# Rework of the per-pair score matmuls for the selected and window attention branches

A Trainium2 kernel in Tile, reviewed for correctness before it was run.

## The reference

~~~python
import math
import jax, jax.numpy as jnp
from jax import lax
import numpy as np
D_MODEL = 1024
BATCH = 1
SEQ = 256
DEPTH = 1
MEM_LEN = 256
HEAD_DIM = 64
N_HEADS = D_MODEL // HEAD_DIM
N_KV_GROUPS = 4
HEADS_PER_GROUP = N_HEADS // N_KV_GROUPS
CMP_BLOCK = 32
CMP_STRIDE = 16
SEL_BLOCK = 64
SEL_TOP_N = 16
WINDOW = 512
Q_BLOCK = 128
SEL_Q_CHUNK = 16
CONV_CH = D_MODEL
CONV_WIDTH = 31
X_HEADS = 4
X_HEAD_DIM = D_MODEL // X_HEADS
D_FF = int(math.ceil(8 * D_MODEL / 3 / 256)) * 256
REL_BUCKETS = 32
REL_MAX_DIST = 128
EPS = 1e-6
SPLIT_SIZES = (
    2 * CONV_CH,
    N_HEADS * HEAD_DIM,
    N_KV_GROUPS * HEAD_DIM,
    N_KV_GROUPS * HEAD_DIM,
    N_KV_GROUPS * HEAD_DIM,
    N_KV_GROUPS * HEAD_DIM,
    N_KV_GROUPS * HEAD_DIM,
    N_KV_GROUPS * HEAD_DIM,
    3 * N_HEADS,
    D_MODEL,
    D_MODEL,
)
N_IN = sum(SPLIT_SIZES)
SPLIT_POINTS = tuple(int(v) for v in np.cumsum(SPLIT_SIZES)[:-1])
kernel_name = "hybrid_conformer_nsa_block"
def rms_norm(x, g):
    xf = x.astype(jnp.float32)
    y = xf * lax.rsqrt(jnp.mean(xf * xf, axis=-1, keepdims=True) + EPS)
    return (y * g.astype(jnp.float32)).astype(x.dtype)
def layer_norm(x, g, b):
    xf = x.astype(jnp.float32)
    mu = jnp.mean(xf, axis=-1, keepdims=True)
    xc = xf - mu
    y = xc * lax.rsqrt(jnp.mean(xc * xc, axis=-1, keepdims=True) + EPS)
    return (y * g.astype(jnp.float32) + b.astype(jnp.float32)).astype(x.dtype)
def t5_bucket(dist):
    n = jnp.maximum(dist, 0)
    max_exact = REL_BUCKETS // 2
    nf = jnp.maximum(n, 1).astype(jnp.float32)
    large = max_exact + (jnp.log(nf / max_exact) / math.log(REL_MAX_DIST / max_exact)
                         * (REL_BUCKETS - max_exact)).astype(jnp.int32)
    large = jnp.minimum(large, REL_BUCKETS - 1)
    return jnp.where(n < max_exact, n, large)
def masked_softmax(s, mask):
    s = jnp.where(mask, s, -1e30)
    m = jnp.max(s, axis=-1, keepdims=True)
    p = jnp.where(mask, jnp.exp(s - m), 0.0)
    return p / jnp.maximum(jnp.sum(p, axis=-1, keepdims=True), 1e-30)
def conv_module(u, dw_w, dw_b, ln_g, ln_b, pw_w):
    a, gt = jnp.split(u, 2, axis=-1)
    v = a * jax.nn.sigmoid(gt)
    v = lax.conv_general_dilated(
        v, dw_w[:, None, :], window_strides=(1,),
        padding=((CONV_WIDTH - 1, 0),),
        dimension_numbers=("NWC", "WIO", "NWC"),
        feature_group_count=CONV_CH) + dw_b
    v = jax.nn.silu(layer_norm(v, ln_g, ln_b))
    return v @ pw_w
def compress_blocks(blocks, pos, w1, w2):
    z = blocks + pos[None, None, :, None, :]
    z = jnp.einsum("bnlgd,lde->bnge", z, w1)
    return jax.nn.silu(z) @ w2
def nsa_attention(q, kc, vc, ks, vs, kw, vw, gate_logits, cmp_pos, cmp_w1, cmp_w2, rel_bias):
    B, S = q.shape[0], q.shape[1]
    G, R, Dh = N_KV_GROUPS, HEADS_PER_GROUP, HEAD_DIM
    scale = 1.0 / math.sqrt(Dh)
    qg = q.reshape(B, S, G, R, Dh)
    t = jnp.arange(S)
    n_cmp = (S - CMP_BLOCK) // CMP_STRIDE + 1
    cidx = np.arange(n_cmp)[:, None] * CMP_STRIDE + np.arange(CMP_BLOCK)[None, :]
    k_cmp = compress_blocks(kc[:, cidx], cmp_pos[0], cmp_w1[0], cmp_w2[0])
    v_cmp = compress_blocks(vc[:, cidx], cmp_pos[1], cmp_w1[1], cmp_w2[1])
    c_end = jnp.arange(n_cmp) * CMP_STRIDE + CMP_BLOCK - 1
    dist_c = t[:, None] - c_end[None, :]
    bias_c = rel_bias[t5_bucket(dist_c)].reshape(S, n_cmp, G, R).transpose(2, 3, 0, 1)
    s_c = jnp.einsum("bsgrd,bngd->bgrsn", qg, k_cmp).astype(jnp.float32) * scale + bias_c
    p_cmp = masked_softmax(s_c, dist_c >= 0)
    o_cmp = jnp.einsum("bgrsn,bngd->bsgrd", p_cmp.astype(v_cmp.dtype), v_cmp)
    n_sel = S // SEL_BLOCK
    top_n = min(SEL_TOP_N, n_sel)
    jj = np.arange(n_cmp)[:, None] * CMP_STRIDE
    mm0 = np.arange(n_sel)[None, :] * SEL_BLOCK
    overlap = ((jj < mm0 + SEL_BLOCK) & (jj + CMP_BLOCK > mm0)).astype(np.float32)
    imp = jnp.einsum("bgrsn,nm->bsgm", p_cmp, jnp.asarray(overlap))
    blk_t = (t // SEL_BLOCK)[:, None]
    mm = jnp.arange(n_sel)[None, :]
    forced = (mm == 0) | (mm == blk_t) | (mm == blk_t - 1)
    valid = mm <= blk_t
    score = jnp.where(forced[None, :, None, :], jnp.inf,
                      jnp.where(valid[None, :, None, :], imp, -jnp.inf))
    _, sel_idx = lax.top_k(score, top_n)
    ksg = ks.reshape(B, n_sel, SEL_BLOCK, G, Dh).transpose(0, 3, 1, 2, 4)
    vsg = vs.reshape(B, n_sel, SEL_BLOCK, G, Dh).transpose(0, 3, 1, 2, 4)
    bias_g = rel_bias.reshape(REL_BUCKETS, G, R)
    nc = S // SEL_Q_CHUNK
    q_ch = qg.reshape(B, nc, SEL_Q_CHUNK, G, R, Dh).swapaxes(0, 1)
    i_ch = sel_idx.reshape(B, nc, SEL_Q_CHUNK, G, top_n).swapaxes(0, 1)
    starts = jnp.arange(nc) * SEL_Q_CHUNK
    b_ix = jnp.arange(B)[:, None, None, None]
    g_ix = jnp.arange(G)[None, None, :, None]
    n_keys = top_n * SEL_BLOCK
    def sel_chunk(args):
        qc, ic, st = args
        kg = ksg[b_ix, g_ix, ic].reshape(B, SEL_Q_CHUNK, G, n_keys, Dh)
        vg = vsg[b_ix, g_ix, ic].reshape(B, SEL_Q_CHUNK, G, n_keys, Dh)
        kpos = (ic[..., None] * SEL_BLOCK + jnp.arange(SEL_BLOCK)).reshape(B, SEL_Q_CHUNK, G, n_keys)
        tq = st + jnp.arange(SEL_Q_CHUNK)
        dist = tq[None, :, None, None] - kpos
        bias = bias_g[t5_bucket(dist), g_ix]
        s = jnp.einsum("bqgrd,bqgkd->bqgrk", qc, kg).astype(jnp.float32) * scale \
            + bias.swapaxes(-1, -2)
        p = masked_softmax(s, (dist >= 0)[:, :, :, None, :])
        return jnp.einsum("bqgrk,bqgkd->bqgrd", p.astype(vg.dtype), vg)
    o_slc = lax.map(sel_chunk, (q_ch, i_ch, starts)).swapaxes(0, 1).reshape(B, S, G, R, Dh)
    nq = S // Q_BLOCK
    kwp = jnp.pad(kw, ((0, 0), (WINDOW, 0), (0, 0), (0, 0)))
    vwp = jnp.pad(vw, ((0, 0), (WINDOW, 0), (0, 0), (0, 0)))
    q_bl = qg.reshape(B, nq, Q_BLOCK, G, R, Dh).swapaxes(0, 1)
    def win_block(args):
        qb, i = args
        start = i * Q_BLOCK
        kb = lax.dynamic_slice_in_dim(kwp, start, Q_BLOCK + WINDOW, axis=1)
        vb = lax.dynamic_slice_in_dim(vwp, start, Q_BLOCK + WINDOW, axis=1)
        tq = start + jnp.arange(Q_BLOCK)
        kpos = start - WINDOW + jnp.arange(Q_BLOCK + WINDOW)
        dist = tq[:, None] - kpos[None, :]
        mask = (dist >= 0) & (dist < WINDOW) & (kpos[None, :] >= 0)
        bias = rel_bias[t5_bucket(dist)].reshape(Q_BLOCK, Q_BLOCK + WINDOW, G, R).transpose(2, 3, 0, 1)
        s = jnp.einsum("bqgrd,bkgd->bgrqk", qb, kb).astype(jnp.float32) * scale + bias
        p = masked_softmax(s, mask)
        return jnp.einsum("bgrqk,bkgd->bqgrd", p.astype(vb.dtype), vb)
    o_win = lax.map(win_block, (q_bl, jnp.arange(nq))).swapaxes(0, 1).reshape(B, S, G, R, Dh)
    g = jax.nn.sigmoid(gate_logits).reshape(B, S, 3, G, R, 1)
    o = g[:, :, 0] * o_cmp + g[:, :, 1] * o_slc + g[:, :, 2] * o_win
    return o.reshape(B, S, N_HEADS * HEAD_DIM)
def hybrid_mixer(h, w_in, conv_dw_w, conv_dw_b, conv_ln_g, conv_ln_b, conv_pw_w,
                 cmp_pos, cmp_w1, cmp_w2, w_out, rel_bias):
    B, S = h.shape[0], h.shape[1]
    (u_conv, q, kc, vc, ks, vs, kw, vw, g_nsa_heads, g_conv, g_attn) = jnp.split(
        h @ w_in, SPLIT_POINTS, axis=-1)
    kv_shape = (B, S, N_KV_GROUPS, HEAD_DIM)
    conv_out = conv_module(u_conv, conv_dw_w, conv_dw_b, conv_ln_g, conv_ln_b, conv_pw_w)
    nsa_out = nsa_attention(
        q.reshape(B, S, N_HEADS, HEAD_DIM),
        kc.reshape(kv_shape), vc.reshape(kv_shape), ks.reshape(kv_shape),
        vs.reshape(kv_shape), kw.reshape(kv_shape), vw.reshape(kv_shape),
        g_nsa_heads.reshape(B, S, 3, N_HEADS), cmp_pos, cmp_w1, cmp_w2, rel_bias)
    y = jax.nn.sigmoid(g_conv) * conv_out + jax.nn.sigmoid(g_attn) * nsa_out
    return y @ w_out
def cross_attention(h, mem, wq, wkv, wo):
    B, S = h.shape[0], h.shape[1]
    M = mem.shape[1]
    q = (h @ wq).reshape(B, S, X_HEADS, X_HEAD_DIM)
    k, v = jnp.split(mem @ wkv, 2, axis=-1)
    k = k.reshape(B, M, X_HEADS, X_HEAD_DIM)
    v = v.reshape(B, M, X_HEADS, X_HEAD_DIM)
    s = jnp.einsum("bshd,bmhd->bhsm", q, k).astype(jnp.float32) / math.sqrt(X_HEAD_DIM)
    p = jax.nn.softmax(s, axis=-1).astype(v.dtype)
    o = jnp.einsum("bhsm,bmhd->bshd", p, v).reshape(B, S, X_HEADS * X_HEAD_DIM)
    return o @ wo
def swiglu(h, w_in, w_out):
    a, b = jnp.split(h @ w_in, 2, axis=-1)
    return (jax.nn.silu(a) * b) @ w_out
def setup_inputs(seed: int = 0) -> dict:
    key = jax.random.key(seed)
    ks = jax.random.split(key, 24)
    f32 = jnp.float32
    def nrm(k, shape, scale):
        return jax.random.normal(k, shape, f32) * scale
    def gain(k, shape):
        return 1.0 + 0.02 * jax.random.normal(k, shape, f32)
    return {
        "x": jax.random.normal(ks[0], (BATCH, SEQ, D_MODEL), f32),
        "mem": jax.random.normal(ks[1], (BATCH, MEM_LEN, D_MODEL), f32),
        "norm_mix_g": gain(ks[2], (DEPTH, D_MODEL)),
        "w_in": nrm(ks[3], (DEPTH, D_MODEL, N_IN), D_MODEL ** -0.5),
        "conv_dw_w": nrm(ks[4], (DEPTH, CONV_WIDTH, CONV_CH), CONV_WIDTH ** -0.5),
        "conv_dw_b": nrm(ks[5], (DEPTH, CONV_CH), 0.02),
        "conv_ln_g": gain(ks[6], (DEPTH, CONV_CH)),
        "conv_ln_b": nrm(ks[7], (DEPTH, CONV_CH), 0.02),
        "conv_pw_w": nrm(ks[8], (DEPTH, CONV_CH, D_MODEL), CONV_CH ** -0.5),
        "cmp_pos": nrm(ks[9], (DEPTH, 2, CMP_BLOCK, HEAD_DIM), 0.1),
        "cmp_w1": nrm(ks[10], (DEPTH, 2, CMP_BLOCK, HEAD_DIM, HEAD_DIM), (CMP_BLOCK * HEAD_DIM) ** -0.5),
        "cmp_w2": nrm(ks[11], (DEPTH, 2, HEAD_DIM, HEAD_DIM), HEAD_DIM ** -0.5),
        "w_out": nrm(ks[12], (DEPTH, D_MODEL, D_MODEL), D_MODEL ** -0.5),
        "norm_x_g": gain(ks[13], (DEPTH, D_MODEL)),
        "xq_w": nrm(ks[14], (DEPTH, D_MODEL, X_HEADS * X_HEAD_DIM), D_MODEL ** -0.5),
        "xkv_w": nrm(ks[15], (DEPTH, D_MODEL, 2 * X_HEADS * X_HEAD_DIM), D_MODEL ** -0.5),
        "xo_w": nrm(ks[16], (DEPTH, X_HEADS * X_HEAD_DIM, D_MODEL), (X_HEADS * X_HEAD_DIM) ** -0.5),
        "norm_ffn_g": gain(ks[17], (DEPTH, D_MODEL)),
        "ffn_in_w": nrm(ks[18], (DEPTH, D_MODEL, 2 * D_FF), D_MODEL ** -0.5),
        "ffn_out_w": nrm(ks[19], (DEPTH, D_FF, D_MODEL), D_FF ** -0.5),
        "rel_bias": nrm(ks[20], (REL_BUCKETS, N_HEADS), 0.5),
        "final_norm_g": gain(ks[21], (D_MODEL,)),
    }
def reference(x, mem, norm_mix_g, w_in, conv_dw_w, conv_dw_b, conv_ln_g, conv_ln_b,
              conv_pw_w, cmp_pos, cmp_w1, cmp_w2, w_out, norm_x_g, xq_w, xkv_w, xo_w,
              norm_ffn_g, ffn_in_w, ffn_out_w, rel_bias, final_norm_g):
    for l in range(DEPTH):
        h = rms_norm(x, norm_mix_g[l])
        x = x + hybrid_mixer(h, w_in[l], conv_dw_w[l], conv_dw_b[l], conv_ln_g[l], conv_ln_b[l],
                             conv_pw_w[l], cmp_pos[l], cmp_w1[l], cmp_w2[l], w_out[l], rel_bias)
        h = rms_norm(x, norm_x_g[l])
        x = x + cross_attention(h, mem, xq_w[l], xkv_w[l], xo_w[l])
        h = rms_norm(x, norm_ffn_g[l])
        x = x + swiglu(h, ffn_in_w[l], ffn_out_w[l])
    return rms_norm(x, final_norm_g)
_drawn_inputs = setup_inputs
def setup_inputs(seed=0):
    import zlib
    import numpy as np
    out = dict(_drawn_inputs(seed))
    spreads = {}
    factors = {'norm_mix_g': 6.244,
     'conv_dw_b': 11.177,
     'conv_ln_g': 20.724,
     'conv_ln_b': 21.775,
     'cmp_pos': 3.526,
     'norm_x_g': 142.515,
     'norm_ffn_g': 11.169,
     'final_norm_g': 20.835}
    for name, (base, spread) in spreads.items():
        noise = np.random.default_rng([zlib.crc32(name.encode()), seed]).standard_normal(out[name].shape)
        drawn = base * np.exp(spread * noise) if base else spread * noise
        out[name] = __import__('jax').numpy.asarray(drawn.astype(out[name].dtype))
    for name, factor in factors.items():
        out[name] = (out[name] * factor).astype(out[name].dtype)
    return out
~~~

## The kernel before

This version passed the check below.

Parts that the change does not touch are left out, as marked.

~~~python
import math
from contextlib import ExitStack
from itertools import chain
import concourse.bass as bass
import concourse.tile as tile
from concourse import mybir
from concourse._compat import with_exitstack
F32 = mybir.dt.float32
F32R = mybir.dt.float32r
AF = mybir.ActivationFunctionType
ALU = mybir.AluOpType
AX = mybir.AxisListType
P = 128
D = 1024
S = 256
NB = D // P
HEADS = 16
GROUPS = 4
HD = 64
TAPS = 31
PAD = TAPS - 1
D_FF = 2816
NF = D_FF // P
BUCKETS = 32
MAX_DIST = 128
EPS = 1e-6
BIG = 1e30
NCMP = 15
MIX = 6
FIRST_G, LAST_G = 23, 10
WARM = 10
CHUNKS = (
# ... lines 33 to 39 left out
CHUNK_AT = {n: i for i, n in enumerate(CHUNKS)}
PP_GMIX, PP_GX, PP_GF, PP_GO, PP_LG, PP_LB, PP_DB = (NB * i for i in range(7))
PP_DW = 7 * NB
PP_POS = PP_DW + NB * TAPS
PP_W2K = PP_POS + 32
PP_W2V = PP_W2K + P
PP_END = PP_W2V + HD
CP_ID, CP_CM, CP_HM = 0, P, P + 2
CP_GS = CP_HM + 8
CP_END = CP_GS + 3 * HEADS
# ... lines 50 to 73 left out
CROWS, CGROUPS = _groups()
RT_CB = 512
RT_END = RT_CB + 16 * HEADS
# ... lines 77 to 92 left out
):
    nc = tc.nc
    PSUM = bass.MemoryType.PSUM
    sb = ctx.enter_context(tc.tile_pool(name="sb", bufs=1))
    mmp = ctx.enter_context(tc.tile_pool(name="mmp", bufs=2, space=PSUM))
    axp = ctx.enter_context(tc.tile_pool(name="axp", bufs=1, space=PSUM))
    drp = ctx.enter_context(tc.tile_pool(name="drp", bufs=1, space=bass.MemoryType.DRAM))
    def long(name, slot, shape=(P, NB, S), dt=F32):
        return sb.tile(list(shape), dt, tag=f"L{slot}", name=name)
    def longs(names, slots, dt=F32R):
        return [long(n, i, dt=dt) for n, i in zip(names, slots)]
    def twin(name, dt=F32R):
        t = sb.tile([P, 2, NB, S], dt, tag="LL", name=name)
        return t, t[:, 0], t[:, 1]
    def small(name, shape, dt=F32, tag=None, bufs=1):
        return sb.tile(shape, dt, tag=tag or name, name=name, bufs=bufs)
    def bank(name):
        four.append(0)
        if "s" in four[0] and len(four) % 2:
            return axp.tile([P, 2, S], F32, tag="s", name=name, bufs=2)
        return mmp.tile([P, 2, S], F32, tag="mm", name=name)
    four = ["s"]
    def aux(name, shape, tag, bufs):
        return axp.tile(shape, F32, tag=tag, name=name, bufs=bufs)
# ... lines 117 to 169 left out
    last = []
    def in_line():
        return behind(*last)
    def rows(ps, w, x, i, nat=False, line=True, ks=range(4)):
        for row, (wi, xi) in enumerate(((0, 0), (0, 1), (1, 0))):
            for b in range(2):
                cs = slice(b * P, b * P + P)
                for k in ks:
                    kb = 4 * i + k
                    lhsT, rhs = (x[xi][:, kb, cs], w[wi][:, k]) if nat else (w[wi][:, k, cs], x[xi][:, kb])
                    with in_line() if line else ExitStack():
                        mm = nc.tensor.matmul(ps[:, b], lhsT=lhsT, rhs=rhs, start=row + b + kb == 0, stop=kb == NB - 1 and row == 2 and b == 1)
            if line:
                last[:] = [mm]
            yield
    def sweep(*args, **kw):
        for _ in rows(*args, **kw):
            pass
    in_order = CHUNKS[CHUNK_AT["ks"]:CHUNK_AT["pw0"]]
    def gemm(name, x, nat=False):
        ps = bank(f"ps_{name}")
        for i in range(2):
            sweep(ps, halved(name, i), x, i, nat, name in in_order)
        return ps
    def gemm_nat(name, x):
        return gemm(name, x, True)
    def whole(name, x):
        ps = bank(f"ps_{name}")
        for i in range(2):
            w = raw(name, i)
            for k in range(4):
                kb = 4 * i + k
                for b in range(2):
                    cs = slice(b * P, b * P + P)
                    mm = nc.tensor.matmul(ps[:, b], lhsT=w[:, k, cs], rhs=x[:, kb], start=kb + b == 0, stop=kb == NB - 1 and b == 1)
        last[:] = [mm]
        return ps
    def by_halves(names, x):
        pss = [bank(f"ps_{n}") if j < 2 else aux(f"ps_{n}", [P, 2, S], "s", 2) for j, n in enumerate(names)]
        for i in range(2):
            for n, ps in zip(names, pss):
                sweep(ps, halved(n, i), x, i, line=False)
                if i:
                    yield n, ps
# ... lines 214 to 223 left out
    def newton(v, name):
# ... lines 225 to 234 left out
        return g
    def rnorm(sq, name, scale=1.0, tag="o"):
        ps = aux(f"rn_{name}", [P, 2, 2], tag, 1)
        sqs = sq if isinstance(sq, list) else [sq]
        for i, sq in enumerate(sqs):
            for tb in range(2):
                nc.tensor.matmul(ps[:, tb], lhsT=sq[:, tb * P:tb * P + P], rhs=ones[:, 0:2], start=i + tb == 0,
                                 stop=i == len(sqs) - 1 and tb == 1)
        r = small(f"r_{name}", [P, 2], tag="rnat", bufs=2)
        if name == "l":
            nc.vector.tensor_scalar(out=r, in0=ps[:, :, 0], scalar1=EPS, scalar2=None, op0=ALU.add)
            return newton(r, name)
        root = nc.scalar.activation(r, ps[:, :, 0], AF.Sqrt, scale=scale, bias=eps256 if scale != 1.0 else eps1)
        first[name] = root, nc.vector.reciprocal(r, r)
        return r
    def spread(r, name, tag="o"):
        ps = aux(f"sp_{name}", [P, S], tag, 1)
        for tb in range(2):
            nc.tensor.matmul(ps[:, tb * P:tb * P + P], lhsT=r[:, tb:tb + 1].to_broadcast([P, P]), rhs=ident,
                             start=True, stop=True)
        return ps
    warm = aux("warm", [P, P], "o", 1)
    for _ in range(WARM):
        nc.tensor.matmul(warm, lhsT=ones, rhs=ones, start=True, stop=True)
    memh, meml, hh, hl, kxh, kxl = longs(("memh", "meml", "hh", "hl", "kxh", "kxl"), range(6))
    mem, h = (memh, meml), (hh, hl)
# ... lines 261 to 273 left out
    def kx(j):
        ps = gemm(f"k{j}", mem) if j else whole("k0", mem_t)
        with behind(*first["x3"] if j > 1 else ()):
            part(kxh[:, 2 * j:2 * j + 2], kxl[:, 2 * j:2 * j + 2], ps[:])
    kx(0)
    for i in range(2):
        hs = slice(4 * i, 4 * i + 4)
        part(memh[:, hs], meml[:, hs], mem_t[:, hs])
    kx(1)
    for i in range(2):
        hs = slice(4 * i, 4 * i + 4)
        nc.scalar.activation(sq[:, hs], xt_t[:, hs], AF.Square)
    for n in (4, 2):
        nc.vector.tensor_tensor(out=sq[:, 0:n], in0=sq[:, 0:n], in1=sq[:, n:2 * n], op=ALU.add)
    r1 = spread(rnorm([sq[:, 0], sq[:, 1]], "1"), "1")
    first["k2_1"] = first["1"]
    for i in range(4):
        hs = slice(2 * i, 2 * i + 2)
        for kb in (2 * i, 2 * i + 1):
            vec = nc.vector.scalar_tensor_tensor(out=hf[:, kb], in0=xt_t[:, kb], scalar=col(PP_GMIX, kb),
                                                 in1=r1, op0=ALU.mult, op1=ALU.mult)
        first[f"x{i}"] = part(hh[:, hs], hl[:, hs], hf[:, hs])
        if i == 2:
            first["k3_1"] = first["x0"][0], vec
# ... lines 298 to 306 left out
    def taps_v(j, ts, out):
        acc = aux(f"yp{j}", [P, 2, S], "pt", 2)
        for t in ts:
            for i in range(2):
                k = j + i
                v, w = vt[k][:, t:t + S], col(PP_DW + TAPS * k, t)
                if t == ts[0]:
                    nc.vector.tensor_scalar(out=acc[:, i], in0=v, scalar1=w, scalar2=col(PP_DB, k) if t == 0 else 0.0,
                                            op0=ALU.mult, op1=ALU.add)
                else:
                    nc.vector.scalar_tensor_tensor(out=out[:, i] if t == ts[-1] else acc[:, i], in0=v, scalar=w,
                                                   in1=acc[:, i], op0=ALU.mult, op1=ALU.add)
                yield
    def taps_g(j, ts):
        y = yt[:, j:j + 2]
        for t in ts:
            pr = y if t == 0 else small(f"vw{j}_{t}", [P, 2, S], tag="vw", bufs=4)
            for i in range(2):
                v, w = vt[j + i][:, t:t + S], col(PP_DW + TAPS * (j + i), t)
                if t % MIX == MIX - 1:
                    nc.gpsimd.tensor_scalar(out=pr[:, i], in0=v, scalar1=w, scalar2=0.0, op0=ALU.mult, op1=ALU.add)
                else:
                    nc.scalar.activation(pr[:, i], v, AF.Identity, scale=w, bias=col(PP_DB, j + i) if t == 0 else 0.0)
            if t > 0:
                nc.gpsimd.tensor_tensor(out=y, in0=y, in1=pr, op=ALU.add)
            yield
    def joined(j, other):
        nc.gpsimd.tensor_tensor(out=yt[:, j:j + 2], in0=yt[:, j:j + 2], in1=other, op=ALU.add)
        yield
    part01, part67 = (small(n, [P, 2, S], tag="pr", bufs=4) for n in ("part01", "part67"))
    taps = range(TAPS)
    on_v = chain(taps_v(0, taps[FIRST_G:], part01), taps_v(2, taps, yt[:, 2:4]), taps_v(6, taps[LAST_G:], part67))
# ... lines 339 to 358 left out
    with behind(loads["u6_1"]):
        nc.sync.dma_start(relt, rel)
        nc.sync.dma_start(cbt, cb)
    rel_ps = aux("rel_ps", [P, 384], "s", 2)
    nc.tensor.matmul(rel_ps, lhsT=relt[:, 0:P], rhs=relt[:, P:512],
                     start=True, stop=True)
    nsc = small("nsc", [P, 2, HEADS, 16])
    cb_ps = aux("cb_ps", [P, 2, 16, HEADS], "s", 2)
    for qb in range(2):
        for i, ns in enumerate(CGROUPS):
            n0, n1 = ns[0], ns[-1] + 1
            nc.tensor.matmul(cb_ps[:, qb, n0:n1].rearrange("p n h -> p (n h)"), lhsT=cbt[:, i, qb * P:qb * P + P],
                             rhs=relt[:, RT_CB + 16 * n0:RT_CB + 16 * n1], start=True, stop=True)
    nc.scalar.activation(nsc, cb_ps.rearrange("p q n h -> p q h n"), AF.Copy)
    rel_sb = small("rel_sb", [HEADS, 384], tag="pr", bufs=4)
    nc.scalar.activation(rel_sb, rel_ps[:HEADS], AF.Copy)
    line = drp.tile([HEADS, 8, 384], F32, name="line")
    nc.sync.dma_start(line, rel_sb.unsqueeze(1).to_broadcast([HEADS, 8, 384]))
    row = line[:]
    def bias_of(hp):
# ... lines 379 to 382 left out
        return t
    w1t = long("w1t", 14, (P, 2, 16, HD))
    with behind(loads["u7_1"]):
        nc.sync.dma_start(w1t, w1)
    zz = small("zz", [P, 2, 4 * 64], tag="pr", bufs=4)
    nc.vector.memset(zz, 0.0)
    kvt = long("kvt", 11, (P, 2, GROUPS, S))
    zins = long("zins", 13, (P, 2, 16, GROUPS, 16))
    for kv, name in enumerate(("kc", "vc")):
        ps = whole(name, hf)
        kc = kvt[:, kv]
# ... lines 394 to 407 left out
    kcp = small("kcp", [P, GROUPS, 2, 16], F32R)
    vcs = small("vcs", [P, 2, HD], tag="sg", bufs=3)
    vals = long("vals", 12, (P, 2, HEADS * HD))
    vcm = vals[:, 0].rearrange("p (h d) -> p h d", h=HEADS)
    vst = vals[:, 1].rearrange("p (t b c) -> p t b c", t=2, b=2)
    def hidden():
        z_ps = aux("z_ps", [P, 64], "o", 1)
        for l in range(16):
            for kv in range(2):
                nc.tensor.matmul(z_ps[HD * kv:HD * kv + HD], lhsT=w1t[:, kv, l], rhs=zins[:, kv, l].rearrange("p g n -> p (g n)"),
                                 start=l == 0, stop=l == 15)
        zs = small("zs", [P, 64], tag="zs", bufs=2)
        sig = nc.scalar.activation(zs, z_ps, AF.Sigmoid)
        with behind(sig):
            nc.scalar.activation(small("exps", [P, 1]), eps1, AF.Exp)
        nc.vector.tensor_tensor(out=zz[:HD, 0, :64], in0=z_ps[:HD], in1=zs[:HD], op=ALU.mult)
        nc.vector.tensor_tensor(out=zs[HD:], in0=z_ps[HD:], in1=zs[HD:], op=ALU.mult)
        nc.vector.tensor_copy(
            zz[HD:, 1].rearrange("p (g r n) -> p g r n", g=GROUPS, r=4),
            zs[HD:].rearrange("p (g n) -> p g n", g=GROUPS).unsqueeze(2).to_broadcast([HD, GROUPS, 4, 16]))
    def compressed():
        kc_ps = aux("kc_ps", [P, GROUPS, 16], "s0", 1)
        nc.tensor.matmul(kc_ps, lhsT=ppt[:, PP_W2K:PP_W2K + P], rhs=zz[:, 0, :64].rearrange("p (g n) -> p g n", g=GROUPS),
                         start=True, stop=True)
        part(kcp[:, :, 0], kcp[:, :, 1], kc_ps[:])
        vc_ps = aux("vc_ps", [P, 2, HD], "o", 1)
        for i in range(2):
            nc.tensor.matmul(vc_ps[:, i], lhsT=zz[:, 1, i * P:i * P + P], rhs=ppt[:, PP_W2V:PP_W2V + HD],
                             start=True, stop=True)
        nc.scalar.activation(vcs, vc_ps, AF.Copy)
    qt = twin("qt")[1:]
    for j in range(4):
        ps = whole(f"q{j}", hf)
        q0, q1 = ([qt[j // 2][:, 4 * (j % 2) + 2 * b + k] for b in range(2)] for k in range(2))
        for b in range(2):
            nc.scalar.activation(q0[b][0:64], ps[0:64, b], AF.Copy, scale=-0.125)
            act = nc.scalar.activation(q1[b][64:128], ps[64:128, b], AF.Copy, scale=-0.125)
        for b in range(2):
            nc.vector.scalar_tensor_tensor(out=q0[b][64:128], in0=ps[0:64, b], scalar=-0.125, in1=f(q0[b][0:64]),
# ... lines 447 to 450 left out
        with behind(*last):
            if j == 0:
                hidden()
            elif j == 2:
                compressed()
    kdh, kdl = (long(n, i, (P, GROUPS, 2, S), F32R) for n, i in (("kdh", 10), ("kdl", 14)))
    def keys(br, ps):
        for lo, g in ((0, 0), (64, 1)):
            for to in (lo, 64 - lo):
                act = nc.scalar.activation(kdh[to:to + 64, g::2, br], ps[lo:lo + 64], AF.Copy)
        for lo, g in ((0, 0), (64, 1)):
            vec = nc.vector.tensor_tensor(out=kdl[lo:lo + 64, g::2, br], in0=ps[lo:lo + 64],
                                          in1=f(kdh[lo:lo + 64, g::2, br]), op=ALU.subtract)
        convolve(0, 3, act, vec)
    keys(0, gemm("ks", h))
    ps_kw = gemm("kw", h)
    for br, name in enumerate(("vs", "vw")):
        ps = gemm_nat(name, h)
        if br:
            with behind(splits["vw_1"][0]):
                keys(1, ps_kw)
        act = nc.scalar.activation(vst[:, :, br], ps, AF.Copy)
        convolve(2 * TAPS * br, 3 + TAPS * br, act, splits[name + "_1"][1])
    ng = 3 * HEADS
    wg = small("wg", [P, NB, 64], tag="p0", bufs=2)
    with behind(loads["vw_0"]):
        nc.sync.dma_start(wg, wgn)
    g_ps = aux("g_ps", [P, S], "s0", 1)
    for kb in range(NB):
        with behind(*last[-1:]):
            mm = nc.tensor.matmul(g_ps[64 * (kb % 2):64 * (kb % 2) + 64], lhsT=wg[:, kb], rhs=hf[:, kb], start=kb < 2, stop=kb >= NB - 2)
    last[:] = [mm]
    sgn = small("sgn", [P, S], tag="sg", bufs=3)
    igd = small("igd", [P, HEADS, 2, 2])
# ... lines 485 to 493 left out
    def layer_norm_centre(total):
        mu = aux("mu", [P, S], "o", 1)
        nc.tensor.matmul(mu, lhsT=ones, rhs=total, start=True, stop=True)
        for j in range(0, NB, 2):
            js = slice(j, j + 2)
            nc.vector.tensor_tensor(out=yt[:, js], in0=yt[:, js], in1=mu.unsqueeze(1).to_broadcast([P, 2, S]),
                                    op=ALU.subtract)
    def layer_norm_squares():
        ssum = small("ssum", [P, 2, S], tag="vw", bufs=4)
        for j in range(0, NB, 2):
            js = slice(j, j + 2)
            if j == 0:
                nc.scalar.activation(ssum, yt[:, js], AF.Square)
            else:
                sq2 = small(f"sq2_{j}", [P, 2, S], tag="vt", bufs=4)
                nc.scalar.activation(sq2, yt[:, js], AF.Square)
                nc.vector.tensor_tensor(out=ssum, in0=ssum, in1=sq2, op=ALU.add)
        return folded(ssum, nc.vector)
    def layer_norm_scale(r):
        rl = small("rl", [P, S], tag="sg", bufs=3)
        nc.scalar.activation(rl, spread(r, "l"), AF.Copy)
        for j in range(0, NB, 2):
            js = slice(j, j + 2)
            nc.vector.tensor_tensor(out=yt[:, js], in0=yt[:, js], in1=rl.unsqueeze(1).to_broadcast([P, 2, S]), op=ALU.mult)
    def halved_tangent(j, ps):
        nc.scalar.activation(sga[:, 2 * j:2 * j + 2], ps, AF.Tanh, scale=0.5)
    def gate(j, few=iter(())):
        ps = bank(f"ps_ga{j}")
        for i in range(2):
            for _ in rows(ps, halved(f"ga{j}", i), h, i):
                for _ in range(4):
                    next(few, None)
        halved_tangent(j, ps)
    gate(0)
    sums = small("sums", [P, HEADS, 2, 2])
    sumc = small("sumc", [P, 2, HEADS])
    mins = small("mins", [P, HEADS, 2, 2])
    def qh(hd, qb):
        return qt[hd // 8][:, hd % 8, qb * P:qb * P + P]
    def compressed_scores():
        for qb in range(2):
            cs_ps = aux(f"cs_ps{qb}", [P, HEADS, 2, 16], "pt", 2)
            for hd in range(HEADS):
                with in_line():
                    last[:] = [nc.tensor.matmul(cs_ps[:, hd], lhsT=qh(hd, qb), rhs=kcp[:, hd // 4], start=True, stop=True)]
                yield
            for i in range(2):
                nc.vector.tensor_tensor(out=nsc[:, qb], in0=cs_ps[:, :, i], in1=nsc[:, qb], op=ALU.add)
    few = compressed_scores()
    four[0] = ""
    gate(1, few)
    with behind(splits["ga1_1"][0], raw_gates):
        for br in range(2):
            for lo, g in ((0, 0), (64, 1)):
                nc.scalar.activation(kdl[64 - lo:128 - lo, g::2, br], kdl[lo:lo + 64, g::2, br], AF.Copy)
    gt_ps = aux("gt_ps", [P, 2, ng], "o", 1)
    for tb in range(2):
        nc.tensor.matmul(gt_ps[:, tb], lhsT=sgn[:, tb * P:tb * P + P], rhs=cpt[:, CP_GS:CP_GS + ng], start=tb == 0, stop=tb == 1)
    sgt = small("sgt", [P, 2, ng], tag="sg", bufs=3)
    nc.scalar.activation(sgt, gt_ps, AF.Exp, scale=-1.0)
    for to, g in ((igc, sgt[:, :, 0:HEADS]), (igd.rearrange("p h t b -> p t b h"),
                                              sgt[:, :, HEADS:3 * HEADS].rearrange("p t (b h) -> p t b h", b=2))):
        nc.vector.tensor_scalar(out=to, in0=g, scalar1=2.0, scalar2=2.0, op0=ALU.mult, op1=ALU.add)
    def heads_of(hp):
        return 2 * hp, 2 * hp + 1
    def scores(hp):
        g = hp // 2
        nbp = bias_of(hp)
        s0 = aux(f"s0_{hp}", [P, 2, 2, P], "s0", 1)
        p0 = small(f"p0_{hp}", [P, 2, 2, P], tag="p0", bufs=2)
        p1 = []
        for k, hd in enumerate(heads_of(hp)):
            s1 = aux(f"s1_{hd}", [P, 2, S], "s", 2)
            with in_line():
                for i, t in enumerate((kdh, kdl)):
                    nc.tensor.matmul(s1, lhsT=qh(hd, 1), rhs=t[:, g].rearrange("p b t -> p (b t)"), start=i == 0, stop=i == 1)
                for i, t in enumerate((kdh, kdl)):
                    mm = nc.tensor.matmul(s0[:, k], lhsT=qh(hd, 0), rhs=t[:, g, :, 0:P], start=i == 0, stop=i == 1)
            p1.append(small(f"p1_{hd}", [P, 2, S], tag="pr", bufs=4))
            for br in range(2):
                nc.vector.tensor_tensor_reduce(out=p1[k][:, br], in0=s1[:, br], in1=nbp[:, k], scale=1.0, scalar=3e38,
                                               op0=ALU.add, op1=ALU.min, accum_out=mins[:, hd, 1, br:br + 1])
        last[:] = [mm]
        for k, hd in enumerate(heads_of(hp)):
            for br in range(2):
                least = nc.vector.tensor_tensor_reduce(out=p0[:, k, br], in0=s0[:, k, br], in1=nbp[:, k, P:S], scale=1.0, scalar=3e38,
                                               op0=ALU.add, op1=ALU.min, accum_out=mins[:, hd, 0, br:br + 1])
        first["scores"] = least,
        return p0, p1
    def weights(hp, p0, p1):
        exp = []
        for k, hd in enumerate(heads_of(hp)):
            for br in range(2):
                exp.append(nc.scalar.activation(p1[k][:, br], p1[k][:, br], AF.Exp, scale=-1.0, bias=mins[:, hd, 1, br:br + 1],
                                                accum_out=sums[:, hd, 1, br:br + 1]))
        for k, hd in enumerate(heads_of(hp)):
            for br in range(2):
                exp.append(nc.scalar.activation(p0[:, k, br], p0[:, k, br], AF.Exp, scale=-1.0, bias=mins[:, hd, 0, br:br + 1],
                                                accum_out=sums[:, hd, 0, br:br + 1]))
        sc = sums[:, 2 * hp:2 * hp + 2].rearrange("p h t b -> p (h t b)")
        nc.vector.scalar_tensor_tensor(out=sc, in0=sc, scalar=1e-30, in1=igd[:, 2 * hp:2 * hp + 2].rearrange("p h t b -> p (h t b)"),
                                       op0=ALU.max, op1=ALU.mult)
        nc.vector.reciprocal(sc, sc)
        for k, hd in enumerate(heads_of(hp)):
            for br in range(2):
                nc.vector.tensor_scalar(out=p1[k][:, br], in0=p1[k][:, br], scalar1=sums[:, hd, 1, br:br + 1],
                                        scalar2=None, op0=ALU.mult)
                nc.vector.tensor_scalar(out=p0[:, k, br], in0=p0[:, k, br], scalar1=sums[:, hd, 0, br:br + 1],
                                        scalar2=None, op0=ALU.mult)
        return exp
    copies = []
    def turned(name, srcs):
        ps = aux(f"pt_{name}", [P, 4, P], *(("pt", 2) if name[0] == "a" else ("s0", 1)))
        with in_line():
            for i, src in enumerate(srcs):
                mm = nc.tensor.transpose(ps[:, i], src, ident)
        last[:] = [mm]
        t = small(f"ptt_{name}", [P, 4, P], tag="vt" if name[0] == "a" else "vw", bufs=4)
        copies.append(nc.scalar.activation(t, ps, AF.Copy))
        return t
    def output(hp, ta, tb):
        o_ps = aux(f"o_{hp}", [P, S], "o", 1)
        gs = slice(hp // 2 * HD, hp // 2 * HD + HD)
        with in_line():
            nc.tensor.matmul(o_ps, lhsT=vcm[:, 2 * hp:2 * hp + 2].rearrange("p h d -> p (h d)"), rhs=pct[:, hp // 4],
                             start=True, stop=False)
            for br in range(2):
                for k in range(2):
                    nc.tensor.matmul(o_ps[HD * k:HD * k + HD, P:S], lhsT=vst[:, 1, br, gs], rhs=tb[:, 2 * k + br],
                                     start=False, stop=False)
                for k in range(2):
                    mm = nc.tensor.matmul(o_ps[HD * k:HD * k + HD], lhsT=vst[:, 0, br, gs],
                                          rhs=ta[k][:, 2 * br:2 * br + 2].rearrange("p t q -> p (t q)"),
                                          start=False, stop=br == 1)
        last[:] = [mm]
        nc.vector.scalar_tensor_tensor(out=sga[:, hp], in0=sga[:, hp], scalar=1.0, in1=o_ps, op0=ALU.add, op1=ALU.mult)
    vxh, vxl = (long(n, i, (P, 2, D), F32R) for n, i in (("vxh", 2), ("vxl", 3)))
    def between():
        for name in ["ga2", "ga3"] + [f"gc{j}" for j in range(4)] + [f"v{j}" for j in range(4)]:
            j, gate = int(name[-1]), name[0] == "g"
            ps = bank(f"ps_{name}")
            for i in range(2):
                for n, _ in enumerate(rows(ps, halved(name, i), h if gate else mem, i, not gate)):
                    for _ in range(4):
                        next(few, None)
                    if i and n == 2:
                        if name[:2] == "ga":
                            halved_tangent(j, ps)
                        elif gate:
                            nc.scalar.activation(sgc[:, 2 * j:2 * j + 2], ps, AF.Copy)
                        else:
                            part(vxh[:, :, 256 * j:256 * j + 256], vxl[:, :, 256 * j:256 * j + 256], ps[:])
                    yield
# ... lines 647 to 659 left out
    with behind(exp[-1]):
        nc.scalar.activation(nsc, nsc, AF.Exp, scale=-1.0)
    nc.vector.tensor_reduce(out=sumc, in_=nsc, axis=AX.X, op=ALU.add)
    nc.vector.scalar_tensor_tensor(out=sumc, in0=sumc, scalar=1e-30, in1=igc, op0=ALU.max, op1=ALU.mult)
# ... lines 664 to 668 left out
    pct = small("pct", [P, 2, S], tag="vw", bufs=4)
    for hp, n in enumerate((7, 7, 6, 6, 6, 6, 6, 4)):
        if hp < 7:
            with behind(*[vec] * (hp == 0)):
                p.append(scores(hp + 1))
            if hp == 0:
                first["gc1_0"] = first["scores"]
                with behind(*first["scores"]):
                    hm = cpt[:, CP_HM:CP_HM + 8].unsqueeze(2).to_broadcast([P, 8, HD])
                    for i in range(2):
                        nc.vector.tensor_tensor(out=vcm[:, 8 * i:8 * i + 8], in0=vcs[:, i].unsqueeze(1).to_broadcast([P, 8, HD]),
                                                in1=hm, op=ALU.mult)
            if hp:
                weights(hp + 1, *p[hp + 1])
        with behind(*last):
# ... lines 684 to 687 left out
            elif hp == 5:
                layer_norm_scale(total)
        late = 3 if 0 < hp < 7 else 2
        rest(n - 1 - late)
        if hp == 0:
            pc_ps = aux("pc_ps", [P, 4, P], "o", 1)
            with in_line():
                for qb in range(2):
                    for i in range(2):
                        mm = nc.tensor.transpose(pc_ps[:, 2 * i + qb], nsc[:, qb, 8 * i:8 * i + 8].rearrange("p h n -> p (h n)"), ident)
            last[:] = [mm]
            nc.scalar.activation(pct.rearrange("p i q -> p (i q)"), pc_ps.rearrange("p i q -> p (i q)"), AF.Copy)
        p0, p1 = p[hp]
        ta = [turned(f"a{hd}", [q for br in range(2) for q in (p0[:, k, br], p1[k][:, br, 0:P])])
              for k, hd in enumerate(heads_of(hp))]
        rest(1)
        tb = turned(f"b{hp}", [p1[k][:, br, P:S] for k in range(2) for br in range(2)])
        if hp == 0:
            with behind(copies[-1]):
# ... lines 707 to 712 left out
    def pw(j):
        js = slice(2 * j, 2 * j + 2)
        nc.vector.tensor_tensor(out=sgc[:, js], in0=gemm(f"pw{j}", (zh, zl)), in1=sgc[:, js], op=ALU.mult)
    def silu_and_gate(first_mark, gate_mark):
        marks = [first_mark]
        for j in range(0, NB, 2):
            js = slice(j, j + 2)
            with behind(*marks[-2:]):
                for k in (j, j + 1):
                    nc.scalar.activation(yt[:, k], yt[:, k], AF.Silu, scale=col(PP_LG, k), bias=col(PP_LB, k))
                marks.append(part(zh[:, js], zl[:, js], yt[:, js])[0])
        with behind(marks[-1], gate_mark):
            for j in range(4):
                js = slice(2 * j, 2 * j + 2)
                nc.scalar.activation(sgc[:, js], sgc[:, js], AF.Sigmoid)
    four[0] = "s"
# ... lines 729 to 733 left out
    for j in range(4):
        js = slice(2 * j, 2 * j + 2)
        nc.vector.tensor_tensor(out=sgc[:, js], in0=sgc[:, js], in1=sga[:, js], op=ALU.add)
        part(yh[:, js], yl[:, js], sgc[:, js])
    def residual(products, xin, gain, name, slots):
        xo = long(f"x_{name}", slots[0])
        g, gh, gl = twin(f"g_{name}") if len(slots) == 1 else (None, *longs((f"gh_{name}", f"gl_{name}"), slots[1:]))
        acc = small(f"acc_{name}", [P, S], tag="vw", bufs=4)
        for j, (n, ps) in enumerate(products):
            js = slice(2 * j, 2 * j + 2)
            nc.vector.tensor_tensor(out=xo[:, js], in0=ps, in1=xin[:, js], op=ALU.add)
            s2 = small(f"s2_{n}", [P, 2, S], tag="pr", bufs=4)
            nc.scalar.activation(s2, xo[:, js], AF.Square)
            for b in range(2):
                k = 2 * j + b
                nc.scalar.activation(gh[:, k], xo[:, k], AF.Copy, scale=col(gain, k))
                nc.vector.scalar_tensor_tensor(out=gl[:, k], in0=xo[:, k], scalar=col(gain, k), in1=f(gh[:, k]),
                                               op0=ALU.mult, op1=ALU.subtract)
                if k == 0:
                    nc.gpsimd.tensor_copy(acc, s2[:, b])
                else:
                    nc.gpsimd.tensor_tensor(out=acc, in0=acc, in1=s2[:, b], op=ALU.add)
        return xo, (gh, gl) if g is None else g, acc
    xr = long("xr", 9)
    with behind(loads["pw3_1"]):
# ... lines 759 to 764 left out
    def turned_in(order):
        for n, (o, lhsT, rhs) in enumerate(order):
            with in_line():
                mm = nc.tensor.matmul(o, lhsT=lhsT, rhs=rhs, start=n == 0, stop=n == len(order) - 1)
        last[:] = [mm]
    def xq(j):
        ps = bank(f"ps_xq{j}")
        for i in range(2):
            for n, _ in enumerate(rows(ps, halved(f"xq{j}", i), xg, i)):
                if i and n == 2:
                    queries[j] = [small(f"xq{c}{j}", [P, 2, S], F32R, tag="vt", bufs=4) for c in "hl"]
                    part(queries[j][0][:], queries[j][1][:], ps[:])
                yield
    def xscores(j):
        s_ps = aux(f"xs{j}", [P, 2, S], "s", 2)
        qh_, ql_ = queries[j]
        blocks = [(qb, db) for qb in range(2) for db in range(2)]
        turned_in([(s_ps[:, qb], q[:, db, qb * P:qb * P + P], k[:, 2 * j + db])
                   for q, k in ((qh_, kxh), (qh_, kxl), (ql_, kxh)) for qb, db in blocks])
        nc.vector.tensor_reduce(out=xmax[:, j], in_=s_ps, axis=AX.X, op=ALU.max)
        nc.vector.scalar_tensor_tensor(out=xneg[:, j], in0=xmax[:, j], scalar=-1.0, in1=r16, op0=ALU.mult, op1=ALU.mult)
        px[j] = small(f"px{j}", [P, 2, S], tag="pr", bufs=4)
        for qb in range(2):
            nc.scalar.activation(px[j][:, qb], s_ps[:, qb], AF.Exp, scale=r16[:, qb:qb + 1], bias=xneg[:, j, qb:qb + 1],
                                 accum_out=xsum[:, j, qb:qb + 1])
        nc.vector.reciprocal(xsum[:, j], xsum[:, j])
        for qb in range(2):
            nc.vector.tensor_scalar(out=px[j][:, qb], in0=px[j][:, qb], scalar1=xsum[:, j, qb:qb + 1], scalar2=None,
                                    op0=ALU.mult)
    def xturned(j):
        pt = aux(f"xpt{j}", [P, 2, S], "pt", 2)
        with in_line():
            for qb in range(2):
                for mb in range(2):
                    mm = nc.tensor.transpose(pt[:, mb, qb * P:qb * P + P], px[j][:, qb, mb * P:mb * P + P], ident)
        last[:] = [mm]
        js = slice(2 * j, 2 * j + 2)
        part(pxh[:, js], pxl[:, js], pt[:])
    def xout(j):
        o_ps = aux(f"xo_ps{j}", [P, 2, S], "o", 1)
        blocks = [(db, mb) for db in range(2) for mb in range(2)]
        turned_in([(o_ps[:, db], v[:, mb, 256 * j + db * P:256 * j + db * P + P], p[:, 2 * j + mb])
                   for v, p in ((vxh, pxh), (vxl, pxh), (vxh, pxl)) for db, mb in blocks])
        js = slice(2 * j, 2 * j + 2)
        part(oxh[:, js], oxl[:, js], o_ps[:])
    def in_turn():
# ... lines 811 to 834 left out
        xscores(3)
        pss += [aux(f"ps_xo{j}", [P, 2, S], "s", 2) for j in range(2, 4)]
        xturned(2)
        xo(1, 0, (0, 1))
# ... lines 839 to 859 left out
    def residual_first():
        banks = [[aux(f"fo{c}_{tb}", [P, 512], t, n) for tb, (t, n) in enumerate(ts)]
                 for c, ts in enumerate(((("pt", 2), ("pt", 2)), (("o", 1), ("s0", 1))))]
        for c in range(2):
            for tb in range(2):
                for k in range(4):
                    nc.tensor.matmul(banks[c][tb][:, k * P:k * P + P], lhsT=x2[:, 4 * c + k, tb * P:tb * P + P], rhs=ident,
                                     is_transpose=True, start=k == 0, stop=False)
        return banks
    gf = long("gf", 11, (P, 2, 512))
    nc.sync.dma_start(gf, gfo)
    for j in range(NF):
        hs = chunk(f"f{j}")
        ab = small(f"ab{j}", [P, 2, S], tag="pr", bufs=4)
        for b in range(2):
            ps = bank(f"ps_f{j}_{b}") if j % 2 == 0 else aux(f"ps_f{j}_{b}", [P, 2, S], "s", 2)
            cs = slice(b * P, b * P + P)
            for kb in range(NB):
                nc.tensor.matmul(ps, lhsT=hs[kb // 4][0][:, kb % 4, cs], rhs=fg[:, :, kb], start=kb == 0, stop=False)
            for kb in range(NB):
                nc.tensor.matmul(ps[:, 1], lhsT=hs[kb // 4][1][:, kb % 4, cs], rhs=fg[:, 0, kb], start=False, stop=kb == NB - 1)
            nc.scalar.activation(ab[:, b], ps[:, 0], AF.Copy)
            nc.vector.tensor_tensor(out=ab[:, b], in0=ps[:, 1], in1=ab[:, b], op=ALU.add)
# ... lines 883 to 893 left out
    ss, rr = small("ss", [P, 2, 2]), small("rr", [P, 2])
    wide = slice(0, 512)
    def to_output(c, tb, his, los):
        ts = slice(tb * P, tb * P + P)
        for k0, hi in his.items():
            for k in range(2):
                kb = k0 + k
                th, tl = (u[kb // 8][:, kb % 8, ts] for u in (uh, ul))
                for t, w in ((th, hi), (th, los[k0]), (tl, hi)):
                    nc.tensor.matmul(accs[c][tb], lhsT=t, rhs=w[:, k], start=False, stop=kb == NF - 1 and t is tl)
    def square(tb, c, cs, at):
        nc.scalar.activation(junk[:, tb, c, cs], accs[c][tb][:, cs], AF.Square, accum_out=ss[:, tb, at:at + 1])
    def gained(tb, c, cs):
        nc.vector.tensor_tensor(out=x3[:, tb, c, cs], in0=accs[c][tb][:, cs], in1=gf[:, c, cs], op=ALU.mult)
    def root(tb, at):
        nc.scalar.activation(rr[:, tb:tb + 1], ss[:, tb, at:at + 1], AF.Sqrt, scale=1.0 / D, bias=ss[:, tb, 0:1])
        r = rr[:, tb:tb + 1]
        nc.vector.reciprocal(r, r)
# ... lines 912 to 940 left out
    scaled(1, 1, wide, r)
    nc.scalar.activation(x3[:, 1, 0, 0:320], x3[:, 1, 0, 0:320], AF.Copy, scale=r)
    nc.gpsimd.tensor_scalar(out=x3[:, 1, 0, 320:512], in0=x3[:, 1, 0, 320:512], scalar1=r, scalar2=0.0, op0=ALU.mult, op1=ALU.add)
    to_dram(nc.scalar, 1, 0)
    to_dram(nc.sync, 1, 1)
_OUTS = [((S, D), "float32")]
def kernel(**inputs):
# ... lines 948 to 1026 left out
    for name, a in ins.items():
        a = _np.ascontiguousarray(a)
        arrays[f"in_{name}_dram"] = a
        args.append(nc.dram_tensor(f"in_{name}_dram", a.shape, _mybir.dt.from_np(a.dtype), kind="ExternalInput").ap())
    for i, (shape, dtype) in enumerate(_OUTS):
        dt = _mybir.dt.from_np(_np.dtype(dtype))
        args.append(nc.dram_tensor(f"out_{i}_dram", shape, dt, kind="ExternalOutput").ap())
# ... lines 1034 to 1039 left out
~~~

## The change

The change cuts TensorE time in `scores(hp)`. Each query tile stacks its high and low float32r parts on 128 partitions, so one full-height product with `kdh` yields both terms against the high keys. The `kdl` correction now uses only the 64 partitions that hold the high query part. The even head's correction uses array rows 0-63 and the odd head's uses rows 64-127, in an order meant to let the two heads overlap while writing different PSUM banks.

~~~diff
--- before.py
+++ after.py
@@ -560,19 +560,23 @@
         g = hp // 2
         nbp = bias_of(hp)
         s0 = aux(f"s0_{hp}", [P, 2, 2, P], "s0", 1)
         p0 = small(f"p0_{hp}", [P, 2, 2, P], tag="p0", bufs=2)
-        p1 = []
-        for k, hd in enumerate(heads_of(hp)):
-            s1 = aux(f"s1_{hd}", [P, 2, S], "s", 2)
-            with in_line():
-                for i, t in enumerate((kdh, kdl)):
-                    nc.tensor.matmul(s1, lhsT=qh(hd, 1), rhs=t[:, g].rearrange("p b t -> p (b t)"), start=i == 0, stop=i == 1)
-                for i, t in enumerate((kdh, kdl)):
-                    mm = nc.tensor.matmul(s0[:, k], lhsT=qh(hd, 0), rhs=t[:, g, :, 0:P], start=i == 0, stop=i == 1)
-            p1.append(small(f"p1_{hd}", [P, 2, S], tag="pr", bufs=4))
+        pair = heads_of(hp)
+        p1 = [small(f"p1_{hd}", [P, 2, S], tag="pr", bufs=4) for hd in pair]
+        s1 = [aux(f"s1_{hd}", [P, 2, S], "s", 2) for hd in pair]
+        with in_line():
+            for k, hd in enumerate(pair):
+                nc.tensor.matmul(s1[k], lhsT=qh(hd, 1), rhs=kdh[:, g].rearrange("p b t -> p (b t)"), start=True, stop=False)
+            for k, hd in enumerate(pair):
+                nc.tensor.matmul(s0[:, k], lhsT=qh(hd, 0), rhs=kdh[:, g, :, 0:P], start=k == 0, stop=False)
+            for k, qb in ((0, 0), (1, 1), (0, 1), (1, 0)):
+                hs = slice(HD * k, HD * k + HD)
+                keys = kdl[hs, g].rearrange("p b t -> p (b t)") if qb else kdl[hs, g, :, 0:P]
+                mm = nc.tensor.matmul(s1[k] if qb else s0[:, k], lhsT=qh(pair[k], qb)[hs], rhs=keys, start=False, stop=True)
+        for k, hd in enumerate(pair):
             for br in range(2):
-                nc.vector.tensor_tensor_reduce(out=p1[k][:, br], in0=s1[:, br], in1=nbp[:, k], scale=1.0, scalar=3e38,
+                nc.vector.tensor_tensor_reduce(out=p1[k][:, br], in0=s1[k][:, br], in1=nbp[:, k], scale=1.0, scalar=3e38,
                                                op0=ALU.add, op1=ALU.min, accum_out=mins[:, hd, 1, br:br + 1])
         last[:] = [mm]
         for k, hd in enumerate(heads_of(hp)):
             for br in range(2):
~~~

## The check

The check is the build for the chip, then a run in the instruction-level simulator with its race detector on. The run must end, and the outputs must be finite and agree with the reference within bounds. The ways it can end:

A. it passes
B. a data race: two accesses to the same memory (SBUF, PSUM or DRAM) that nothing orders, a PSUM bank conflict among them
C. a semaphore race: a wait that different increments can meet, or an increment or clear that is not ordered with a wait and can change what the wait sees
D. deadlock or hang: instructions wait on each other for ever, whether the build finds the cycle, the simulator stops, or the run times out
E. NaN or inf turns up in an output or on the way
F. wrong values: finite, but they differ from the reference by more than the check allows
G. a read of memory that was never written or still holds another tile's data, or an access out of bounds
H. the build refuses the kernel: no space, an operand or instruction that the hardware rules do not allow, or a check of the builder such as low-precision accumulation
I. the chip stops the program with an error

## The review, before the run

**Row tiles against PSUM banks (least trust).** The four corrections run in the order `((0, 0), (1, 1), (0, 1), (1, 0))`.
- Their targets are `s0[:, 0]`, `s1[1]`, `s1[0]`, `s0[:, 1]`, and their array rows are 0-63, 64-127, 0-63, 64-127.
- The Trainium skill's page "PSUM — Partial Sum Buffer" says different row tiles must not write one bank and quadrant at the same time. Each adjacent pair here hits two different banks.
- The two `s0` corrections come first and last. Relative to the first start, `(0,0)` streams 256 columns over 0-256, `(1,1)` 512 over 0-512, `(0,1)` 512 over 256-768, and `(1,0)` 256 over 512-768. So `(0,0)` is done before `(1,0)` starts, and completion stays in program order.

**Could the scheduler break that order?** `in_line()` puts the block behind `last`, but it does not chain the block's matmuls to one another. If the `s0` slot came late, both `s1` corrections could move ahead and leave `(0,0)` next to `(1,0)` on one bank.
- Tag `"s0"` has one buffer, shared with `turned("b…")`. `output(hp)` reads `tb`, the copy out of that bank. If `output` stays ahead of the later score block on the `last` chain, the slot is free by then.
- The VectorE reductions of `scores(1)` sit behind `vec`. Its definition is not shown, but the shown code around it is the compressed softmax, which starts behind `exp[-1]`. That exponential consumes `s0_0`'s minima, so `s0_0` should be released before those reductions; the matmuls of `scores(1)` sit only behind `last`, and the slot is likely free when they start.
- A scheduler that prefers independent work over a just-issued same-bank predecessor remains a small risk.

**Written bits.**
- Each `s1[k]` fills one bank. It gets `start=True` from `kdh`, then one accumulation.
- `s0` is 2×2×128 fp32, which is 2 KiB and one bank. `start=k == 0` clears the bank's bits once, so head 1's first write overwrites and both corrections add. A second `start` would have been fatal here, because head 0 is still open.
- `rows` already uses this single-start idiom.
- `stop=True` occurs twice in the `s0` bank, now under one `start`. On the chip it has no effect.

**Operand halves.**
- `q0[b][0:64]` holds the even head's high part and `q1[b][64:128]` the odd head's. `hs = slice(HD * k, HD * k + HD)` selects exactly those.
- `kdl` needs both halves for every group. `keys` writes one half, and the copy after `gate(1, few)` fills `kdl[64 - lo:128 - lo, g::2, br]`. Nothing unwritten is read.
- `lhsT` and `rhs` start on the same partition, 0 or 64, with K=64 and M=128. Start partition 64 is a legal row-tile position.
- Output sizes match: 512 columns for `s1[k]`, 2×128 for `s0[:, k]`.

**Slots and progress.**
- Both `s1` tiles are now live together. Tag `"s"` has two buffers, and `four[0] = ""` keeps `bank` off that tag during attention.
- The previous pair's `s1` tiles are released by their own reductions, which do not wait on later scores.
- `p1` still takes two of four `"pr"` slots per pair, first written in the same head order.
- `s1_1` is now first written before `s0`. This closes no cycle, because neither waits for the other.

**Readers.** The reductions read `s1[k]` and `s0[:, k]` after their last accumulations through tracked dependencies. VectorE can read `s1[0]` while TensorE writes `s0`, because those are different banks.

**Numerics.** The full `kdl` product also contained low-query times low-key. Dropping it removes a product of two rounding residuals. The other split products in `rows` and `turned_in` already omit that term. Sign and scale stay in `qt`, so the min and `scale=-1.0` exponent logic is unchanged.

**Names.** The local `keys` shadows the outer function only inside `scores`, which never calls it. `mm` ends as the final correction, so `last` still marks the end of the block.

Chances: A 0.72, B 0.12, C 0.01, D 0.02, E 0.01, F 0.04, G 0.02, H 0.05, I 0.01.

Forecast: A.

## The result

The version failed with a data race.

~~~text
PsumBankConflict: PSUM bank conflict (core 0): PE WRITE(s0_0_1941) and the earlier PE WRITE(s0_0_1941) both use PSUM bank 7, partitions 0-31, and nothing orders them: the earlier instruction is PE instruction #1027 and engine PE is only synchronized with PE instructions through #980. PSUM collision: two Tensor Engine matmuls from different row tiles (stationary operands at SBUF partitions 0 and 64, tiling mode 64x128) write the same PSUM bank quadrant (partitions 0-127 and 0-127) without ordering. The PE array runs different row tiles of one tiling mode concurrently; on trn2 this is NRT error 1004 (PSUM_COLLISION) at 4 or more fp32 columns per matmul and silently wrong sums at 1-2 columns. Order the two with a semaphore wait, or put them on different banks. (neuron-cc's scheduler fences such pairs, in a pass concourse does not run; Tile serializes the accesses to each PSUM bank.)
Prior Instruction I-1951 :  PE Matmult out=[dt.float32@s0_0_1941_set:[[512, 128], [1, 256]]] in=[dt.float32r@kdl_1431_set:[[2048, 64], [256, 2], [1, 128]], dt.float32r@qt_1155_set:[[4096, 64], [1, 128]]] start_tensor_calc=False stop_tensor_calc=True tile_size=(64, 128) tile_position=(0, 0) 
Current Instruction I-1954 :  PE Matmult out=[dt.float32@s0_0_1941_set+256:[[512, 128], [1, 256]]] in=[dt.float32r@kdl_1431_set+131072:[[2048, 64], [256, 2], [1, 128]], dt.float32r@qt_1155_set+262400:[[4096, 64], [1, 128]]] start_tensor_calc=False stop_tensor_calc=True tile_size=(64, 128) tile_position=(64, 0)  update:S[PE_49]++1
~~~

## The repair

A later version passed the same check. Against the failing version:

~~~diff
--- before.py
+++ after.py
@@ -562,23 +562,23 @@
         s0 = aux(f"s0_{hp}", [P, 2, 2, P], "s0", 1)
         p0 = small(f"p0_{hp}", [P, 2, 2, P], tag="p0", bufs=2)
         pair = heads_of(hp)
         p1 = [small(f"p1_{hd}", [P, 2, S], tag="pr", bufs=4) for hd in pair]
         s1 = [aux(f"s1_{hd}", [P, 2, S], "s", 2) for hd in pair]
         with in_line():
             for k, hd in enumerate(pair):
                 nc.tensor.matmul(s1[k], lhsT=qh(hd, 1), rhs=kdh[:, g].rearrange("p b t -> p (b t)"), start=True, stop=False)
             for k, hd in enumerate(pair):
-                nc.tensor.matmul(s0[:, k], lhsT=qh(hd, 0), rhs=kdh[:, g, :, 0:P], start=k == 0, stop=False)
-            for k, qb in ((0, 0), (1, 1), (0, 1), (1, 0)):
                 hs = slice(HD * k, HD * k + HD)
-                keys = kdl[hs, g].rearrange("p b t -> p (b t)") if qb else kdl[hs, g, :, 0:P]
-                mm = nc.tensor.matmul(s1[k] if qb else s0[:, k], lhsT=qh(pair[k], qb)[hs], rhs=keys, start=False, stop=True)
+                nc.tensor.matmul(s1[k], lhsT=qh(hd, 1)[hs], rhs=kdl[hs, g].rearrange("p b t -> p (b t)"), start=False, stop=True)
+            for k, hd in enumerate(pair):
+                for i, t in enumerate((kdh, kdl)):
+                    mm = nc.tensor.matmul(s0[:, k], lhsT=qh(hd, 0), rhs=t[:, g, :, 0:P], start=i == 0, stop=i == 1)
         for k, hd in enumerate(pair):
             for br in range(2):
                 nc.vector.tensor_tensor_reduce(out=p1[k][:, br], in0=s1[k][:, br], in1=nbp[:, k], scale=1.0, scalar=3e38,
                                                op0=ALU.add, op1=ALU.min, accum_out=mins[:, hd, 1, br:br + 1])
         last[:] = [mm]
         for k, hd in enumerate(heads_of(hp)):
             for br in range(2):
                 least = nc.vector.tensor_tensor_reduce(out=p0[:, k, br], in0=s0[:, k, br], in1=nbp[:, k, P:S], scale=1.0, scalar=3e38,
                                                op0=ALU.add, op1=ALU.min, accum_out=mins[:, hd, 0, br:br + 1])
~~~

## Why

**The fault.** Two matmuls from different row tiles of the PE array write one PSUM bank with no wait between them. These lines cause it:

`for k, qb in ((0, 0), (1, 1), (0, 1), (1, 0)):`
`hs = slice(HD * k, HD * k + HD)`
`mm = nc.tensor.matmul(s1[k] if qb else s0[:, k], lhsT=qh(pair[k], qb)[hs], rhs=keys, start=False, stop=True)`

| Entry | Partitions | Target |
|---|---|---|
| `(0, 0)` | 0-63 | `s0[:, 0]` |
| `(1, 1)` | 64-127 | `s1[1]` |
| `(0, 1)` | 0-63 | `s1[0]` |
| `(1, 0)` | 64-127 | `s0[:, 1]` |

`s0` has shape `[P, 2, 2, P]`, which is 512 fp32 or 2 KiB per partition: one bank. The first and last entries therefore share a bank, and their stationary operands start at partitions 0 and 64.

**Matching the message.** The prior instruction writes `s0_0_1941_set` with `tile_position=(0, 0)`. The current one writes `s0_0_1941_set+256` with `tile_position=(64, 0)`. An offset of 256 elements is `s0[:, 1]`. The second `qt` offset is 262400 = 64·4096 + 256, which is partition 64, head 1, query block 0. The second `kdl` offset is 131072 = 64·2048, which is partition 64 of group 0. With the name `s0_{hp}`, this is hp = 0. The numbers I-1951 and I-1954 lie three apart, like the first and last entries of the tuple.

Each half writes all 128 partitions, so every quadrant of the bank is shared; the message names partitions 0-31. The earlier write is PE instruction #1027, and PE is known to have synchronized only through #980. Being on one engine, with two matmuls written in between, did not count as ordering between the two row tiles. The old code used full-height operands in these score matmuls, so the question did not arise there.

**The repair.** These lines remove the fault:

`for i, t in enumerate((kdh, kdl)):`
`mm = nc.tensor.matmul(s0[:, k], lhsT=qh(hd, 0), rhs=t[:, g, :, 0:P], start=i == 0, stop=i == 1)`

Both `s0` products are full height again, so no two row tiles meet in that bank. The `s1` corrections keep `[hs]`, but `s1[0]` is written only from rows 0-63 and `s1[1]` only from rows 64-127, besides their full-height `kdh` products. They may still overlap on separate banks. This cures the hazard rather than hiding it, and gives up row tiling for `s0`.

**Lines that do not bear on the race.**
- `start=i == 0` suits the new nesting. Head 0's two products are finished before head 1's start clears the bank's bits.
- Dropping the local `keys` and moving the `s1` corrections ahead of `s0` are part of the rewrite.
- The full-height `s0` correction brings back the low-by-low term, which is only numerics.

**Not settled.** What stands between the two matmuls in the final PE order is not shown; the message gives a queue number only for the earlier one. The message adds "Tile serializes the accesses to each PSUM bank", yet nothing ordered this pair; why is not shown. A wait between the two `s0` corrections, or a separate bank per head, follows the message's advice; both are not run.

## On a chip

It can do harm: the skill page "PSUM — Partial Sum Buffer" says row tiles of one tiling mode writing one bank and quadrant together raise error 1004 at 4 or more fp32 columns, and each of these writes 256. It happens only if the two overlap in time. If they issue as written, with two 512-column matmuls between them, they may not overlap; the final order and timing are not shown.

## The review in hindsight

The review named the right place as least trusted and stated the right rule, then closed it with timing: "So `(0,0)` is done before `(1,0)` starts, and completion stays in program order." That is an estimate of stream lengths, not an ordering.

"Each adjacent pair here hits two different banks" is true of neighbours; the one pair of row tiles that shares a bank got only the timing, while the race detector wanted an order between the two. The review also noted that `in_line()` does not chain the block's matmuls to one another, and called a reorder of them a small risk; the message does not show that any reorder took place.

The code showed the hazard. The review had worked out that `s0` is one bank, and the tuple sends it rows 0-63 first and rows 64-127 last, with no wait or consumer written between. Asking which line orders that pair would have turned up none, which was ground to put B above the 0.12 it got.

## What to carry to other kernels

When a change slices a matmul's operands to part of the partitions, list for each PSUM bank the stationary operand's start partition of every matmul that writes it, over the whole unsynchronized stretch and not just between neighbours. Two different row tiles of one tiling mode on one bank and quadrant need a wait or an explicit drain between them, or separate banks; sharing the PE queue, with other matmuls written in between, did not count as order in the failing run. The version that passed gives each `s1` row tile its own bank and takes `s0` back to full height.
